# A change to a kernel

A Trainium2 kernel in raw Bass. Each change is traced through the code before it is run; then its result is given, and at the end why.

## The inputs

From the reference program:

~~~python
D_MODEL = 1024
BATCH = 1
SEQ = 512
DEPTH = 1
ATT_HEADS = 8
ATT_HEAD_DIM = 64
ATT_WIDTH = ATT_HEADS * ATT_HEAD_DIM
ROPE_FRACTION_DIV = 4
ATT_ROPE_DIM = ATT_HEAD_DIM // ROPE_FRACTION_DIV
ROPE_THETA = 500000.0
IDX_HEADS = 4
IDX_DIM = 64
IDX_ROPE_DIM = IDX_DIM // ROPE_FRACTION_DIV
TOPK_MAX = 256
Q_BLOCK = 128
RET_HEADS = 4
RET_QK_DIM = 64
RET_V_DIM = 128
RET_QK_WIDTH = RET_HEADS * RET_QK_DIM
RET_V_WIDTH = RET_HEADS * RET_V_DIM
RET_CHUNK = 128
RET_THETA = 10000.0
MIX_WIDTH = ATT_WIDTH + RET_V_WIDTH
SPLITS = (ATT_WIDTH, ATT_WIDTH, ATT_WIDTH, ATT_WIDTH,
          IDX_HEADS * IDX_DIM, IDX_DIM, IDX_HEADS,
          RET_QK_WIDTH, RET_QK_WIDTH, RET_V_WIDTH, RET_V_WIDTH)
IN_WIDTH = 4 * ATT_WIDTH + IDX_HEADS * IDX_DIM + IDX_DIM + IDX_HEADS + 2 * RET_QK_WIDTH + 2 * RET_V_WIDTH
EPS = 1e-6
kernel_name = "hymba_dsa_retention_gated_layer"
_drawn_inputs = setup_inputs
def setup_inputs(seed: int = 0) -> dict:
    key = jax.random.key(seed)
    kx, kg, kin, kout, kf = jax.random.split(key, 5)
    x = jax.random.normal(kx, (BATCH, SEQ, D_MODEL), jnp.float32)
    norm_gain = 1.0 + 0.02 * jax.random.normal(kg, (DEPTH, D_MODEL), jnp.float32)
    w_in = jax.random.normal(kin, (DEPTH, D_MODEL, IN_WIDTH), jnp.float32) * (D_MODEL ** -0.5)
    w_out = jax.random.normal(kout, (DEPTH, MIX_WIDTH, D_MODEL), jnp.float32) * (MIX_WIDTH ** -0.5)
    final_gain = 1.0 + 0.02 * jax.random.normal(kf, (D_MODEL,), jnp.float32)
    return {"x": x, "norm_gain": norm_gain, "w_in": w_in, "w_out": w_out, "final_gain": final_gain}
def setup_inputs(seed=0):
    import zlib
    import numpy as np
    out = dict(_drawn_inputs(seed))
    spreads = {}
    factors = {'norm_gain': 2.987, 'final_gain': 2.874}
    for name, (base, spread) in spreads.items():
        noise = np.random.default_rng([zlib.crc32(name.encode()), seed]).standard_normal(out[name].shape)
        drawn = base * np.exp(spread * noise) if base else spread * noise
        out[name] = __import__('jax').numpy.asarray(drawn.astype(out[name].dtype))
    for name, factor in factors.items():
        out[name] = (out[name] * factor).astype(out[name].dtype)
    return out
~~~

## The kernel

This version passes the check below. Parts that the changes do not touch are left out, as marked.

~~~python
from contextlib import ExitStack
import numpy as np
import concourse.bass as bass
from concourse import mybir
F32 = mybir.dt.float32
F32R = mybir.dt.float32r
ALU = mybir.AluOpType
ACT = mybir.ActivationFunctionType
P = 128
SEQ, D_MODEL = 512, 1024
MT = SEQ // P
KT = D_MODEL // P
HEADS, HD = 8, 64
ATT_W = HEADS * HD
IDX_HEADS, IDX_DIM = 4, 64
ROPE_HALF = HD // 4 // 2
ROPE_THETA = 500000.0
TOPK = min(256, SEQ // 4)
RH, RQK, RV = 4, 64, 128
RET_THETA = 10000.0
RET_HALF = RQK // 2
EPS = 1e-6
MASKED = -1e30
TAKEN = -3e38
NEVER = -2e38
IDX_W = IDX_HEADS * IDX_DIM + IDX_DIM + IDX_HEADS
BASE = 4 * ATT_W
CHUNKS = [("idx", BASE, IDX_W), ("q", 0, ATT_W), ("k", ATT_W, ATT_W), ("v", 2 * ATT_W, ATT_W),
          ("ret_qk", BASE + IDX_W, 2 * RH * RQK),
          ("ret_v", BASE + IDX_W + 2 * RH * RQK, RH * RV),
          ("att_gate", 3 * ATT_W, ATT_W),
          ("ret_gate", BASE + IDX_W + 2 * RH * RQK + RH * RV, RH * RV)]
NCH = len(CHUNKS)
CW = 512
OUT_CH = D_MODEL // CW
KH = KT // 2
KQ = 2
QS = KT // KQ
UNITS = QS * (NCH + OUT_CH)
RAW, RING = 3, 6
GROUPS = NCH * MT
OUT_PIECES = [(m, n * CW, CW) for n in range(OUT_CH) for m in range(MT)]
OUT_PIECES[-1:] = [(MT - 1, D_MODEL - CW + w, CW // 2) for w in (0, CW // 2)]
OUT_GROUPS = len(OUT_PIECES)
LEFT = 5 * P
C_V, C_RQK, C_RV, C_AG, C_RG = 3, 4, 5, 6, 7
ATT0 = MT * C_RQK
PAIRS = HEADS // 2
VISITS = [(b, (2 * i, 2 * i + 1), ATT0 + PAIRS * b + 2 * i + 1) for b in range(2) for i in range(PAIRS // 2)]
VISITS += [(b, (p,), ATT0 + PAIRS * b + p) for b in range(2, MT) for p in range(PAIRS)]
NV = len(VISITS)
VISIT_AT = {slot: v for v, (_, _, slot) in enumerate(VISITS)}
HEADS_TO = [sum(2 * len(pairs) for _, pairs, _ in VISITS[:v]) for v in range(NV + 1)]
VISITS_TO = [sum(block < b for block, _, _ in VISITS) for b in range(MT + 1)]
RET0 = MT * C_AG
STASHED = 2
TOPK0 = 6
ROUNDS = TOPK // 8
WARM_UP = 9
BY_K = 2
TAB_WIDTHS = [("att_cos", MT * ROPE_HALF), ("att_sin", MT * 2 * ROPE_HALF),
              ("ret_cos", MT * RET_HALF), ("ret_sin", MT * 2 * RET_HALF), ("decay", RH * P),
              ("xi", 2 * P), ("zeta", RH), ("g_chunk", 2), ("causal", P)]
TAB, TAB_W = {}, 0
for name, width in TAB_WIDTHS:
    TAB[name] = (TAB_W, TAB_W + width)
    TAB_W += width
TAB_EARLY = TAB["att_sin"][1]
IDX_ROW = 6 * IDX_DIM + IDX_HEADS
NORM = KT
FIRST_ROW = SEQ + IDX_W
def tables():
    t = np.zeros((P, TAB_W), np.float32)
    def put(name, a):
        lo, hi = TAB[name]
        t[:, lo:hi] = np.asarray(a, np.float32).reshape(P, hi - lo)
    def rope(half, theta):
        inv = np.float32(1.0) / (np.float32(theta) ** (np.arange(half, dtype=np.float32) / np.float32(half)))
        ang = (np.arange(SEQ, dtype=np.float32)[:, None] * inv[None, :]).astype(np.float32).astype(np.float64)
        c = np.cos(ang).reshape(MT, P, half).transpose(1, 0, 2)
        s = np.sin(ang).reshape(MT, P, half).transpose(1, 0, 2)
        return c, np.stack([-s, s], axis=2)
# ... lines 83 to 97 left out
def first_chunk(x, norm_gain, w_in):
    x = x[0].reshape(SEQ, KT, P).transpose(2, 1, 0)
    w = w_in[0][:, BASE:BASE + IDX_W].reshape(KT, P, IDX_W).transpose(1, 0, 2)
    both = np.concatenate([x, w], axis=2).reshape(P, KT * FIRST_ROW)
    return np.concatenate([norm_gain[0].reshape(KT, P).T, both], axis=1)
def unit_source(u, w_in, w_out):
    c = u // QS
    if c < NCH:
        _, c0, w = CHUNKS[c]
        src = w_in[0]
    else:
        c0, w, src = CW * (c - NCH), CW, w_out[0]
    k0 = KQ * (u % QS)
    return src[k0 * P:(k0 + KQ) * P, c0:c0 + w].rearrange("(k p) c -> p k c", p=P), w
def splits_at(slot):
    u = QS * (slot // MT + 1)
    units = {0: [u], 1: [u + 1], 3: [u + 2, u + 3]}
    return [x for x in units.get(slot % MT, []) if x < UNITS]
def visits_before_mix(m):
    return sum(slot + 1 < GROUPS - 1 + m for _, _, slot in VISITS)
def block_split_at(slot):
    if slot == ATT0 - 3:
        return 0
    v = VISIT_AT.get(slot)
    return VISITS[v][0] + 1 if v is not None and v + 1 < NV and VISITS[v + 1][0] != VISITS[v][0] else None
def visit_heads(v):
    b, pairs, _ = VISITS[v]
    return [(2 * p + hh, hh, slice(i * CW // 2, i * CW // 2 + (b + 1) * P)) for hh in range(2) for i, p in enumerate(pairs)]
def heads_through(v, hh):
    return HEADS_TO[v] + (hh + 1) * len(VISITS[v][1])
def rounds_at(slot):
    done = 0
    for g in range(TOPK0, slot + 1):
        n = min(4 if g <= 9 else 3 if g <= 15 else 2, ROUNDS * (MT - 1) - done)
        done += n
    return range(done - n, done) if slot >= TOPK0 else range(0)
def transposed(g):
    c = g // MT
    if g < 0 or g >= GROUPS or c not in (0, 1, 2, C_RQK):
        return None
    return g if c < 3 else g - MT
def hymba_layer(nc, x, w_in, w_out, final_gain, table, first, out):
    with ExitStack() as ctx:
        def sb(name, shape, dt=F32):
            return ctx.enter_context(nc.sbuf_tensor(name, shape, dt))
        def sem(name):
            return ctx.enter_context(nc.semaphore(name))
# ... lines 145 to 147 left out
        xT_hi = sb("xT_hi", [P, KT, SEQ], F32R)
        xT_lo = sb("xT_lo", [P, KT, SEQ], F32R)
        w_raw = sb("w_raw", [P, RAW, KQ * CW])
        w_hi = sb("w_hi", [P, RING, KQ * CW], F32R)
        w_lo = sb("w_lo", [P, RING, KQ * CW], F32R)
        with nc.sbuf_tensor("k_stack", [P, HEADS, SEQ], F32R) as k_stack:
            pass
        x_h = sb("x_h", [P, MT, D_MODEL])
        h_out = x_h
        qT = sb("qT", [P, PAIRS, SEQ])
        with nc.sbuf_tensor("idx_z", [P, MT, IDX_ROW], F32) as idx_z:
            w_idx = idx_z[:, :, 6 * IDX_DIM:IDX_ROW]
        q_hl = sb("q_hl", [P, HEADS, P], F32R)
        q_lh = sb("q_lh", [P, HEADS, P], F32R)
        with nc.sbuf_tensor("idx_stack", [P, IDX_HEADS + 2, SEQ], F32R) as idx_stack:
            idx_q, idx_kh, idx_kl = idx_stack[:, 0:IDX_HEADS, :], idx_stack[:, IDX_HEADS, :], idx_stack[:, IDX_HEADS + 1, :]
        retT = sb("retT", [P, 6, SEQ])
        qrT, krT, qxT = retT[:, 0:2, :], retT[:, 2:4, :], retT[:, 4:6, :]
        v_att = sb("v_att", [P, MT, ATT_W])
        v_ret = sb("v_ret", [P, MT, RH * RV])
        kz = sb("kz", [P, MT - 1, RH * RQK])
        zt = sb("zt", [P, 2, CW])
        keys = [None] + [sb(f"keys{b}", [P, (b + 1) * P]) for b in range(1, MT)]
        top8 = sb("top8", [P, 8])
        work = sb("work", [P, 4, SEQ])
        prob_odd = sb("prob_odd", [P, 2, SEQ])
        probs = [work[:, 0:2, :], prob_odd[:, :, :]]
        probT = work[:, 2:4, :]
        mix = sb("mix", [P, MT, 2 * ATT_W])
        attT = mix[:, :, 0:ATT_W]
        first_in = [t[:, :, :].rearrange("p m c -> p (m c)") for t in (mix, x_h)]
        gain = first_in[0][:, 0:NORM]
        first_k = [first_in[k // KH][:, lo:lo + FIRST_ROW]
                   for k in range(KT) for lo in [(NORM if k < KH else 0) + (k % KH) * FIRST_ROW]]
        xT_raw = [t[:, 0:SEQ] for t in first_k]
        x_rows = [v_ret[:, 0:2, :], v_ret[:, 2:4, :], v_att[:, 0:2, :], v_att[:, 2:4, :]]
        x_rows = [t.rearrange("p a c -> p (a c)") for t in x_rows]
        th = sb("th", [P, CW])
        tmp = sb("tmp", [P, CW])
        rope_a, rope_b = th, tmp
        st_sb = sb("st_sb", [P, RH * P])
        q_pad = sb("q_pad", [P, 2, 2, P])
        half_rstd_row = sb("half_rstd_row", [P, SEQ])
        state = zt[:, :, :].rearrange("p n (a e) -> p n a e", a=2)
        small = sb("small", [P, 104])
        squares = [half.rearrange("p a c -> p (a c)") for half in (work[:, 0:2, :], work[:, 2:4, :])]
        ssq, rstd, half_rstd = small[:, 8:12], small[:, 12:16], small[:, 16:20]
        row_max = small[:, 0:4]
        neg_max = small[:, 4:8]
        den = small[:, 24:40].rearrange("p (b h) -> p b h", b=2)
        rden = small[:, 40:48].rearrange("p (s h) -> p s h", s=2)
        ret_ms, ret_r, rcoef = small[:, 56:60], small[:, 60:64], small[:, 64:68]
        out_ms, out_ms1, out_rstd = small[:, 92:92 + OUT_GROUPS], small[:, 76:80], small[:, 80:84]
        minus_half, ms_eps = small[:, 84:88], small[:, 88:92]
        x_again = retT[:, 0:4, :]
        fgain = retT[:, 4:6, :].rearrange("p a c -> p (a c)")
        bank = [ctx.enter_context(nc.psum_tensor(f"bank{i}", [P, 512], F32)) for i in range(8)]
        proj_ps, score_ps, trans_ps, att_ps, mid_ps = bank[0:2], bank[2:4], bank[4:6], bank[6], bank[7]
        idx_ps = bank[2:6]
        def sems(names):
            return [sem(n) for n in names.split()]
        tab_early_in, tab_in, fgain_in, left_stored, right_stored = sems(
            "tab_early_in tab_in fgain_in left_stored right_stored")
        first_in_k = [sem(f"first_in_k{k}") for k in range(KQ * BY_K)]
        rows_in = [sem(f"rows_in{m}") for m in range(MT)]
        first_unit_in = [None] * BY_K + [sem(f"first_unit_in{u}") for u in range(BY_K, QS)]
        raw_in = [sem(f"raw_in{i}") for i in range(RAW)]
        again_in = [sem(f"again_in{i}") for i in range(4)]
        warm_up_zero, ident_zero, ident_done, warmed, minus_half_done = sems(
            "warm_up_zero ident_zero ident_done warmed minus_half_done")
        xhi_done, xlo_done = sems("xhi_done xlo_done")
        whi_first = [sem(f"whi_first{u}") for u in range(BY_K)]
        wlo_first = [sem(f"wlo_first{u}") for u in range(BY_K)]
        sq_act, sq_dve, rstd_done, hrstd_done = sems("sq_act sq_dve rstd_done hrstd_done")
        whi_done, wlo_done, w_used, proj_done, z_done, z_scaled = sems(
            "whi_done wlo_done w_used proj_done z_done z_scaled")
        rope_step, rope_done, rope_dve_step, rope_dve_done, t_done, t_evac, kz_done, qx_done = sems("rope_step rope_done rope_dve_step rope_dve_done t_done t_evac kz_done qx_done")
        idx_lo_done, idx_mm, relu_done, score_step, round_step, mask_done = sems(
            "idx_lo_done idx_mm relu_done score_step round_step mask_done")
        klo_done, q_hi_done, q_rest_done, q_lo_done, qk_done, max_done, negmax_done, exp_done = sems(
            "klo_done q_hi_done q_rest_done q_lo_done qk_done max_done negmax_done exp_done")
        rden_done, p_scaled = sems("rden_done p_scaled")
        pt_done, pt_evac, pv_done, y_stashed, att_mixed = sems(
            "pt_done pt_evac pv_done y_stashed att_mixed")
        tanh_done, rgate_done, az_done, agate_done = sems("tanh_done rgate_done az_done agate_done")
        rstd_spread, rstd_turned, rstd_row_done = sems("rstd_spread rstd_turned rstd_row_done")
# ... lines 234 to 240 left out
        def T(name):
            lo, hi = TAB[name]
            return tab[:, lo:hi]
        def z_bank(g):
            return bank[g] if g < MT else proj_ps[g % 2]
        def idx_cols(m):
            return slice(0 if m else IDX_HEADS * IDX_DIM, IDX_W if m else (IDX_HEADS + 1) * IDX_DIM)
        def idx_t_ps(m):
            return bank[(4, 5, 6, 3)[m]]
        def ring_slot(u):
            return (u - QS) % RAW, (u - QS) // RAW + 1
        def raw_unit(u):
            w = unit_source(u, w_in, w_out)[1]
            if u < QS:
                lo = (NORM if KQ * u < KH else 0) + KQ * u % KH * FIRST_ROW
                both = first_in[KQ * u // KH][:, lo:lo + KQ * FIRST_ROW]
                return both.rearrange("p (k c) -> p k c", k=KQ)[:, :, SEQ:]
            return w_raw[:, ring_slot(u)[0], :].rearrange("p (k c) -> p k c", k=KQ)[:, :, 0:w]
        def split_unit(t, u):
            w = unit_source(u, w_in, w_out)[1]
            return t[:, u % RING, :].rearrange("p (k c) -> p k c", k=KQ)[:, :, 0:w]
        def index_rope(pair, a, b):
            ms, heads = slice(2 * pair, 2 * pair + 2), IDX_HEADS + 2
            z = idx_z[:, ms, 0:heads * HD].rearrange("p m (h d) -> p m h d", h=heads)
            ta, tb = (t[:, 0:2 * heads * 2 * ROPE_HALF].rearrange("p (m h d) -> p m h d", m=2, h=heads) for t in (a, b))
            cos = T("att_cos").rearrange("p (m h e) -> p m h e", m=MT, h=1)[:, ms, :, :].broadcast_to([P, 2, heads, ROPE_HALF])
            sin = T("att_sin").rearrange("p (m h d) -> p m h d", m=MT, h=1)[:, ms, :, :].broadcast_to([P, 2, heads, 2 * ROPE_HALF])
            return ta, tb, z, cos, sin
        def rope_halves(x):
            return slice(ROPE_HALF * x, ROPE_HALF * (x + 1)), slice(ROPE_HALF * (1 - x), ROPE_HALF * (2 - x))
        block = ctx.enter_context(nc.Block())
        def cols(b):
            return (b + 1) * P
        @block.sync
        def _(sp):
            def load_unit(u):
                if u >= QS + RAW:
                    sp.wait_ge(wlo_done, u - RAW + 1)
                sp.dma_start(raw_unit(u), unit_source(u, w_in, w_out)[0]).then_inc(raw_in[ring_slot(u)[0]], 16)
            def load_rows(m):
                sp.dma_start(x_rows[m], x[0, m * P:(m + 1) * P, :]).then_inc(rows_in[m], 16)
# ... lines 282 to 302 left out
            sp.wait_ge(ret_mm, MT)
            sp.dma_start(x_again[:, 0, :], x[0, 0:P, 0:CW]).then_inc(again_in[0], 16)
            sp.dma_start(fgain, final_gain.rearrange("(a d) -> a d", a=1).broadcast_to([P, D_MODEL])).then_inc(fgain_in, 16)
            for i in range(1, OUT_CH * MT):
                n, m = i // MT, i % MT
                if i >= 4:
                    sp.wait_ge(h_gained, i - 3)
                    sp.wait_ge(h_sq, i - 3)
                sp.dma_start(x_again[:, i % 4, :], x[0, m * P:(m + 1) * P, n * CW:(n + 1) * CW]).then_inc(again_in[i % 4], 16)
            for m in range(MT):
                sp.wait_ge(left_ready, m + 1)
# ... lines 314 to 317 left out
        def _(pe):
# ... lines 319 to 321 left out
            def first_products(u, kk):
                k = KQ * u + kk
                pe.wait_ge(xhi_done, k + 1)
                if u < BY_K and kk == 0:
                    pe.wait_ge(whi_first[u], 1)
                else:
# ... lines 328 to 332 left out
                for m in range(MT):
                    pe.matmul(z_bank(m)[:, idx_cols(m)], xT_lo[:, k, m * P:(m + 1) * P], split_unit(w_hi, u)[:, kk, idx_cols(m)],
                              start=False, stop=False)
                if u < BY_K and kk == 0:
                    pe.wait_ge(wlo_first[u], 1)
                else:
# ... lines 339 to 343 left out
            def last_products(u, m):
                o, t, c = z_bank(m)[:, idx_cols(m)], slice(m * P, (m + 1) * P), idx_cols(m)
                for kk in range(KQ):
                    k = KQ * u + kk
                    pe.matmul(o, xT_hi[:, k, t], split_unit(w_hi, u)[:, kk, c], start=False, stop=False)
                    pe.matmul(o, xT_hi[:, k, t], split_unit(w_lo, u)[:, kk, c], start=False, stop=False)
                    mm = pe.matmul(o, xT_lo[:, k, t], split_unit(w_hi, u)[:, kk, c], start=False, stop=k == KT - 1)
                mm.then_inc(proj_done, 1)
            def proj(g, q):
                if g < GROUPS:
                    c, m, c0, w = g // MT, g % MT, 0, CHUNKS[g // MT][2]
                else:
                    m, c0, w = OUT_PIECES[g - GROUPS]
                    c, c0 = NCH + c0 // CW, c0 % CW
                u = QS * c + q
                if q == 0:
                    if MT <= g < MT + 2:
                        pe.wait_ge(z_done, g - MT + 1)
                    elif MT + 2 <= g < MT * C_AG + 2:
                        pe.wait_ge(z_done, g - 1)
                    elif MT * C_AG + 2 <= g < MT * C_RG + 2:
                        pe.wait_ge(az_done, g - 2 - MT * C_AG + 1)
                    elif MT * C_RG + 2 <= g < GROUPS + 2:
                        pe.wait_ge(rgate_done, g - 2 - MT * C_RG + 1)
                    elif g >= GROUPS + 2:
                        pe.wait_ge(h_added, g - 2 - GROUPS + 1)
                    if g >= GROUPS:
# ... lines 371 to 376 left out
                for kk in range(KQ):
# ... lines 378 to 380 left out
                    if c == C_AG:
                        e = slice(m * P, (m + 1) * P)
                        pe.matmul(o, hi[:, kk, e], xT_hi[:, k, :], start=first, stop=False)
                        pe.matmul(o, lo[:, kk, e], xT_hi[:, k, :], start=False, stop=False)
# ... lines 385 to 389 left out
                if q == QS - 1:
                    mm.then_inc(proj_done, 1)
                elif m == MT - 1:
                    mm.then_inc(w_used, 1)
            def transpose_group(g):
                i = transposed(g)
                if i is None:
                    return
                pe.wait_ge(rope_done, i + 1)
                if i > MT:
                    pe.wait_ge(t_evac, i)
                if i == 3 * MT:
                    pe.wait_ge(rstd_row_done, 1)
                if 2 * MT < i <= 3 * MT:
                    pe.wait_ge(klo_done, i - 2 * MT)
                for j in range(4):
                    mm = pe.transpose(mid_ps[:, j * P:(j + 1) * P], zt[:, g % 2, j * P:(j + 1) * P], ident)
                mm.then_inc(t_done, 1)
            def transpose_index(m):
                if m == 0:
                    pe.wait_ge(ident_done, 1)
                    pe.wait_ge(rope_done, MT)
                if m == 2:
                    pe.wait_ge(z_scaled, MT)
                for j in range(0 if m else 2, 3):
                    mm = pe.transpose(idx_t_ps(m)[:, j * P:(j + 1) * P], idx_z[:, m, j * P:(j + 1) * P], ident)
                mm.then_inc(t_done, 1)
            def index_logits(b):
                if b == 1:
                    pe.wait_ge(idx_lo_done, MT)
                for h in range(IDX_HEADS):
                    n = IDX_HEADS * (b - 1) + h
                    if n >= IDX_HEADS:
                        pe.wait_ge(relu_done, n - IDX_HEADS + 1)
                    else:
                        pe.wait_ge(z_done, MT)
                    q, o = idx_q[:, h, b * P:(b + 1) * P], idx_ps[h][:, 0:cols(b)]
                    pe.matmul(o, q, idx_kh[:, 0:cols(b)], start=True, stop=False)
                    pe.matmul(o, q, idx_kl[:, 0:cols(b)], start=False, stop=True).then_inc(idx_mm, 1)
            def turn_rstd():
                pe.wait_ge(rstd_spread, 1)
                pe.wait_ge(t_evac, 3 * MT)
                pe.wait_ge(klo_done, MT)
                for m in range(MT):
                    mm = pe.transpose(mid_ps[:, m * P:(m + 1) * P], half_rstd_row[:, m * P:(m + 1) * P], ident)
                mm.then_inc(rstd_turned, 1)
            def values(v):
                b, pairs, _ = VISITS[v]
                if v == VISITS_TO[b] and 1 <= b <= STASHED:
                    pe.wait_ge(y_stashed, b)
                elif v == VISITS_TO[b] and b > STASHED:
                    pe.wait_ge(att_mixed, b)
                pe.wait_ge(pt_evac, 2 * v + 2)
                for i, p in enumerate(pairs):
                    for j in range(b + 1):
                        k = slice(i * CW // 2 + j * P, i * CW // 2 + (j + 1) * P)
                        for hh in range(2):
                            h = 2 * p + hh
                            mm = pe.matmul(att_ps[64 * hh:64 * hh + 64, p * P:(p + 1) * P], v_att[:, j, h * HD:(h + 1) * HD],
                                           probT[:, hh, k], start=(j == 0), stop=(j == b))
                mm.then_inc(pv_done, 1)
            def transpose_probs(v):
                b, pairs, _ = VISITS[v]
                for hh in range(2):
                    pe.wait_ge(p_scaled, heads_through(v, hh))
                    if v >= 1:
                        pe.wait_ge(pt_evac, 2 * v + hh - 1)
                    for m in range(MT):
                        if hh and v == visits_before_mix(m):
                            pe.wait_ge(ret_lo_done, m + 1)
                    for i in range(len(pairs)):
                        for j in range(b + 1):
                            k = slice(i * CW // 2 + j * P, i * CW // 2 + (j + 1) * P)
                            mm = pe.transpose(trans_ps[hh][:, k], probs[v % 2][:, hh, k], ident)
                    mm.then_inc(pt_done, 1)
            def scores(v):
                b = VISITS[v][0]
                pe.wait_ge(klo_done, MT)
                pe.wait_ge(q_lo_done, b + 1)
                pe.wait_ge(q_rest_done, b + 1)
                for h, hh, k in visit_heads(v):
                    if v == 0:
                        pe.wait_ge(relu_done, IDX_HEADS * (MT - 1))
                    else:
                        pe.wait_ge(max_done, heads_through(v - 1, hh))
                    o = score_ps[hh][:, k]
                    pe.matmul(o, q_hl[:, h, :], k_stack[:, h, 0:cols(b)], start=True, stop=False)
                    pe.matmul(o, q_lh[:, h, :], k_stack[:, h, 0:cols(b)], start=False, stop=True).then_inc(qk_done, 1)
            def ret_scores(n):
                pe.wait_ge(t_evac, 4 * MT)
                pe.wait_ge(q_padded, 2 * (n + 1))
                if n >= 1:
                    pe.wait_ge(y_ret_psum, n)
                for p in range(2):
                    mm = pe.matmul(mid_ps[:, 2 * p * P:2 * (p + 1) * P], krT[:, p, n * P:(n + 1) * P],
                                   q_pad[:, p, :, :], start=True, stop=True)
                mm.then_inc(st_mm, 1)
            def ret_kv(n):
                pe.wait_ge(st_evac, n + 1)
                pe.wait_ge(kz_done, n + 1)
                for h in range(RH):
                    r = 64 * (h % 2)
                    mm = pe.matmul(mid_ps[r:r + 64, (h // 2) * RV:(h // 2 + 1) * RV],
                                   kz[:, n, h * RQK:(h + 1) * RQK], v_ret[:, n, h * RV:(h + 1) * RV],
                                   start=True, stop=True)
                mm.then_inc(kv_mm, 1)
            def ret_out(n):
                pe.wait_ge(st_evac, n + 1)
                pe.wait_ge(state_step, RH * min(n + 1, MT - 1))
                for p in range(2):
                    if n:
                        pe.matmul(mid_ps[:, 2 * p * RV:2 * (p + 1) * RV], qxT[:, p, n * P:(n + 1) * P],
                                  state[:, (n - 1) % 2, p, :], start=True, stop=False)
                    for h in (2 * p, 2 * p + 1):
                        mm = pe.matmul(mid_ps[:, h * RV:(h + 1) * RV], st_sb[:, h * P:(h + 1) * P],
                                       v_ret[:, n, h * RV:(h + 1) * RV], start=(n == 0), stop=(n == 0 or h % 2 == 1))
                mm.then_inc(ret_mm, 1)
            def transpose_mix(m):
                pe.wait_ge(ret_mixed, m + 1)
                pe.wait_ge(pt_evac, 2 * visits_before_mix(m))
                if m >= 1:
                    pe.wait_ge(ret_lo_done, m)
                for j in range(KH):
                    e = ATT_W + j * P
                    mm = pe.transpose(trans_ps[1][:, j * P:(j + 1) * P], mix[:, m, e:e + P], ident)
                mm.then_inc(mixT_mm, 1)
            for u in range(QS - 1):
# ... lines 517 to 519 left out
            pe.wait_ge(wlo_done, QS)
            for m in range(MT):
                last_products(QS - 1, m)
            for g in range(MT, GROUPS + OUT_GROUPS):
                proj(g, 0)
                proj(g, 1)
                if g == MT + 1:
                    transpose_index(0)
                    transpose_index(1)
                if g >= RET0 + 1 and (g - RET0) % 2 == 1 and (g - RET0) // 2 < MT - 1:
                    ret_kv((g - RET0) // 2)
                if 0 <= g - (GROUPS - 1) < MT:
                    transpose_mix(g - (GROUPS - 1))
                if g >= MT + 2:
                    transpose_group(g - 2)
                if g == ATT0 - 1:
                    turn_rstd()
                if MT + 2 <= g <= 2 * MT:
                    index_logits(g - MT - 1)
                proj(g, 2)
                proj(g, 3)
                if g == MT + 1:
                    transpose_index(2)
                    transpose_index(3)
                retention = RET0 <= g < RET0 + 2 * MT
                if g in VISIT_AT:
                    scores(VISIT_AT[g])
                if g - 2 in VISIT_AT:
                    values(VISIT_AT[g - 2])
                if retention and (g - RET0) % 2 == 0:
                    ret_scores((g - RET0) // 2)
                if g - 1 in VISIT_AT:
                    transpose_probs(VISIT_AT[g - 1])
                if retention and (g - RET0) % 2:
                    n = (g - RET0) // 2
                    if n == 1:
                        pe.wait_ge(qx_done, MT - 1)
                    ret_out(n)
        @block.scalar
        def _(act):
            def split_hi(u):
                if u >= QS:
                    act.wait_ge(raw_in[ring_slot(u)[0]], 16 * ring_slot(u)[1])
                if u >= RING:
                    c, q = (u - RING) // QS, (u - RING) % QS
                    if q == QS - 1:
                        act.wait_ge(proj_done, MT * (c + 1))
                    else:
                        act.wait_ge(w_used, (QS - 1) * c + q + 1)
                act.activation(split_unit(w_hi, u), raw_unit(u), ACT.Copy).then_inc(whi_done, 1)
            def x_hi(k):
                act.activation(xT_hi[:, k, :], xT_raw[k], ACT.Copy, scale=gain[:, k:k + 1]).then_inc(xhi_done, 1)
            def square_x(m):
                act.wait_ge(rows_in[m], 16)
                if m:
                    act.wait_ge(sq_act, m - 1)
                act.activation(squares[0], x_rows[m], ACT.Square, scale=D_MODEL ** -0.5,
                               accum_out=ssq[:, m:m + 1]).then_inc(sq_act, 1)
            act.wait_ge(ident_done, 1)
            act.activation(half_rstd_row[:, 0:1], ident[:, 0:1], ACT.Exp).then_inc(warmed, 1)
            def first_hi(u, kk):
                act.activation(split_unit(w_hi, u)[:, kk, :], raw_unit(u)[:, kk, :], ACT.Copy).then_inc(whi_done if kk else whi_first[u], 1)
# ... lines 582 to 592 left out
            def project_out(g):
                c, m = g // MT, g % MT
                act.wait_ge(proj_done, g + 1)
                if c == 0:
# ... lines 597 to 602 left out
                    return
                if c == 1 and m % 2 == 0:
                    act.wait_ge(hrstd_done, m // 2 + 1)
                src = z_bank(g)
                scale = rstd[:, m:m + 1]
                i = transposed(g)
                if i is not None:
                    if i >= MT + 2:
                        act.wait_ge(t_done, i - 1)
                    if i >= 3 * MT + 2:
                        act.wait_ge(kz_done, i - 3 * MT - 1)
                    act.activation(zt[:, g % 2, :], src[:, :], ACT.Copy, scale=scale).then_inc(z_done, 1)
                elif c in (C_V, C_RV):
                    dst = (v_att if c == C_V else v_ret)[:, m, :]
                    act.activation(dst, src[:, :], ACT.Copy, scale=scale).then_inc(z_done, 1)
                else:
                    i = g - MT * C_AG
                    if i > MT:
                        act.wait_ge(rgate_done, i - MT)
                    elif i:
                        act.wait_ge(agate_done, i)
                    else:
# ... lines 625 to 628 left out
                    else:
                        act.activation(th[:, :], src[:, :], ACT.Tanh, scale=half_rstd[:, m:m + 1]).then_inc(tanh_done, 1)
            def transposed_out(g):
                i = transposed(g)
                if i is None:
                    return
                c, m = g // MT, g % MT
                t = slice(m * P, (m + 1) * P)
                act.wait_ge(t_done, i + 1)
                if c == 0:
# ... lines 639 to 650 left out
                if i == 3 * MT:
                    act.wait_ge(idx_mm, IDX_HEADS * (MT - 1))
                src = mid_ps[:, :].rearrange("p (a t) -> p a t", a=4)
                dst = {1: qT, C_RQK: retT[:, 0:4, :]}[c][:, :, t]
                act.activation(dst, src, ACT.Copy).then_inc(t_evac, 1)
            def relus(b):
                for h in range(IDX_HEADS):
                    n = IDX_HEADS * (b - 1) + h
                    act.wait_ge(idx_mm, n + 1)
                    if b >= 2:
                        act.wait_ge(score_step, 5 * (b - 2) + h + 1)
                    act.activation(work[:, h, 0:cols(b)], idx_ps[h][:, 0:cols(b)], ACT.Relu).then_inc(relu_done, 1)
            def round_q(b, dst, r, hh):
                return act.activation(dst[r:r + 64, hh::2, :], qT[64 * hh:64 * hh + 64, :, b * P:(b + 1) * P], ACT.Copy)
            def block_q_hi(b):
                if b:
                    act.wait_ge(qk_done, HEADS * b)
                round_q(b, q_hl, 0, 0)
                round_q(b, q_lh, 64, 1).then_inc(q_hi_done, 1)
            def block_q_rest(b):
                round_q(b, q_hl, 0, 1)
                round_q(b, q_lh, 64, 0).then_inc(q_rest_done, 1)
            def exps(v):
                b = VISITS[v][0]
                act.wait_ge(negmax_done, v + 1)
                if v == VISITS_TO[b] and b >= 2:
                    act.wait_ge(rden_done, VISITS_TO[b - 1])
                for i, (h, hh, k) in enumerate(visit_heads(v)):
                    pr = probs[v % 2][:, hh, k]
                    act.activation(pr, pr, ACT.Exp, bias=neg_max[:, i:i + 1], scale=HD ** -0.5,
                                   accum_out=den[:, b % 2, h:h + 1]).then_inc(exp_done, 1)
            def scale_probs(v):
                act.wait_ge(rden_done, v + 1)
                for h, hh, k in visit_heads(v):
                    pr, i = probs[v % 2][:, hh, k], h - 2 * VISITS[v][1][0]
                    act.activation(pr, pr, ACT.Copy, scale=rden[:, v % 2, i:i + 1]).then_inc(p_scaled, 1)
            def stash_y(b):
                act.wait_ge(pv_done, VISITS_TO[b + 1])
                act.wait_ge(q_lo_done, b + 1)
                act.activation(qT[:, :, b * P:(b + 1) * P], att_ps[:, :].rearrange("p (a t) -> p a t", a=PAIRS),
                               ACT.Copy).then_inc(y_stashed, 1)
            def probT_out(v):
                b, pairs, _ = VISITS[v]
                for hh in range(2):
                    act.wait_ge(pt_done, 2 * v + hh + 1)
                    if v >= 1:
                        act.wait_ge(pv_done, v)
                    elif hh == 0:
                        act.wait_ge(score_step, 5 * (MT - 1))
                    if len(pairs) == 1:
                        dst, src = probT[:, hh, 0:cols(b)], trans_ps[hh][:, 0:cols(b)]
                    else:
                        dst, src = (t.rearrange("p (i c) -> p i c", i=2)[:, :, 0:cols(b)]
                                    for t in (probT[:, hh, :], trans_ps[hh][:, :]))
                    act.activation(dst, src, ACT.Copy).then_inc(pt_evac, 1)
            def ret_squares(n):
                act.wait_ge(ret_mm, n + 1)
                for h in range(RH):
                    if h == 0 and n:
                        act.wait_ge(ret_step, 3 * n)
                        act.wait_ge(ret_sq, RH * n)
                    act.activation(st_sb[:, h * RV:(h + 1) * RV], mid_ps[:, h * RV:(h + 1) * RV], ACT.Square, scale=RV ** -0.5,
                                   accum_out=ret_ms[:, h:h + 1]).then_inc(ret_sq, 1)
            def att_hi(m):
                t = slice(m * P, (m + 1) * P)
                act.wait_ge(proj_done, GROUPS - MT + m + 1)
                act.wait_ge(att_mixed, m + 1)
                act.activation(xT_hi[:, 0:KH, t], attT[:, :, t], ACT.Copy).then_inc(att_hi_done, 1)
            def ret_hi(m):
                act.wait_ge(proj_done, GROUPS - MT + m + 1)
                act.wait_ge(mixT_mm, m + 1)
                act.activation(xT_hi[:, KH:KT, m * P:(m + 1) * P], trans_ps[1][:, :].rearrange("p (k t) -> p k t", k=KH),
                               ACT.Copy).then_inc(ret_hi_done, 1)
            def rstd_row():
                act.wait_ge(rstd_turned, 1)
                act.activation(half_rstd_row[:, :], mid_ps[:, :], ACT.Copy).then_inc(rstd_row_done, 1)
            split_hi(QS)
            split_hi(QS + 1)
            project_out(0)
            square_x(0)
            project_out(1)
# ... lines 732 to 737 left out
            for g in range(MT, GROUPS + OUT_GROUPS):
# ... lines 739 to 759 left out
                if next_block is not None:
                    block_q_hi(next_block)
                if g in VISIT_AT:
                    exps(VISIT_AT[g])
                if next_block is not None:
                    block_q_rest(next_block)
                if g - 1 in VISIT_AT:
                    probT_out(VISIT_AT[g - 1])
                if RET0 <= g < RET0 + 2 * MT and (g - RET0) % 2 == 1:
                    ret_squares((g - RET0) // 2)
                for b in range(STASHED):
                    if VISIT_AT.get(g - 2) == VISITS_TO[b + 1] - 1:
                        stash_y(b)
                if g in VISIT_AT:
                    scale_probs(VISIT_AT[g])
                if g - (GROUPS - 2) == MT - 1:
                    att_hi(MT - 1)
                if g >= GROUPS:
# ... lines 778 to 784 left out
                    complete = c0 + w == D_MODEL
                    tile, c0 = c0 // CW * MT + m, c0 % CW
                    if i < OUT_GROUPS - 1:
                        act.activation(st_sb[:, 0:w], x_again[:, tile % 4, c0:c0 + w], ACT.Square,
# ... lines 789 to 797 left out
        def _(pool):
            step = 0
            def xi_times_q(m):
                t = slice(m * P, (m + 1) * P)
                pool.wait_ge(t_evac, 3 * MT + m + 1)
                pool.tensor_tensor(qxT[:, :, t], qrT[:, :, t], T("xi").rearrange("p (a t) -> p a t", a=2),
                                   ALU.mult).then_inc(qx_done, 1)
            def chain(ins):
                nonlocal step
                step += 1
                ins.then_inc(rope_step, 1)
                return step
            def rsqrt(out, ms, eps_at, done, count, more=None):
                n = ms.shape[1]
                if more is None:
                    pool.tensor_scalar(eps_at, ms, EPS, None, ALU.add).then_inc(done, 1)
                else:
                    pool.tensor_scalar(eps_at, ms, more, EPS, ALU.add, ALU.add).then_inc(done, 1)
                pool.wait_ge(done, count + 1)
                pool.tensor_tensor(out, eps_at, minus_half[:, 0:n], ALU.pow).then_inc(done, 1)
                pool.wait_ge(done, count + 2)
# ... lines 819 to 822 left out
            pool.memset(q_pad[:, :, :, :], 0.0).then_inc(q_pad_zeroed, 1)
            pool.memset(idx_z[:, 0, 0:IDX_HEADS * IDX_DIM], 0.0).then_inc(idx_z_zeroed, 1)
            pool.memset(minus_half, -0.5).then_inc(minus_half_done, 1)
            pool.wait_ge(minus_half_done, 1)
            def x_rstd(pair):
                pool.wait_ge(sq_act, 2 * pair + 1)
                pool.wait_ge(sq_dve, 1)
                c = slice(2 * pair, 2 * pair + 2)
                rsqrt(rstd[:, c], ssq[:, c], ms_eps[:, c], rstd_done, 2 * pair)
                pool.tensor_scalar(half_rstd[:, c], rstd[:, c], 0.5, None, ALU.mult).then_inc(hrstd_done, 1)
# ... lines 833 to 843 left out
            for g in range(MT, GROUPS):
# ... lines 845 to 869 left out
                for s in range(2):
                    if i == 4 * MT - 1 and s:
                        pool.wait_ge(q_lo_done, 2)
                    chain(pool.tensor_tensor(ta[:, :, s, :], z[:, :, s, :], cos, ALU.mult))
                    last = chain(pool.tensor_tensor(tb[:, :, s, :], z[:, :, 1 - s, :],
# ... lines 875 to 888 left out
            def pad_q(n):
                if n:
                    pool.wait_ge(st_mm, n)
                else:
                    pool.wait_ge(q_pad_zeroed, 1)
                    pool.wait_ge(qx_done, MT - 1)
                for hh in range(2):
                    if hh:
                        pool.wait_ge(q_padded, 2 * n + 1)
                    r = slice(64 * hh, 64 * hh + 64)
                    pool.tensor_copy(q_pad[r, :, hh, :], qrT[r, :, n * P:(n + 1) * P]).then_inc(q_padded, 1)
                pool.wait_ge(q_padded, 2 * n + 2)
# ... lines 901 to 923 left out
        def _(dve):
            def split_lo(u):
                dve.wait_ge(whi_done, u + 1)
                dve.tensor_tensor(split_unit(w_lo, u), raw_unit(u), split_unit(w_hi, u).bitcast(F32),
                                  ALU.subtract).then_inc(wlo_done, 1)
            dve.memset(th[:, 0:P], 0.0).then_inc(warm_up_zero, 1)
            def x_lo(k):
                dve.wait_ge(xhi_done, k + 1)
                dve.scalar_tensor_tensor(out=xT_lo[:, k, :], in0=xT_raw[k], scalar=gain[:, k:k + 1],
                                         in1=xT_hi[:, k, :].bitcast(F32), op0=ALU.mult,
                                         op1=ALU.subtract).then_inc(xlo_done, 1)
            def square_x(m):
                dve.wait_ge(rows_in[m], 16)
                dve.tensor_tensor_reduce(out=squares[1], in0=x_rows[m], in1=x_rows[m], scale=1.0 / D_MODEL,
                                         scalar=0.0, op0=ALU.mult, op1=ALU.add, accum_out=ssq[:, m:m + 1]).then_inc(sq_dve, 1)
            def scale_z(m):
                dve.wait_ge(z_done, m + 1)
                dve.wait_ge(hrstd_done, m // 2 + 1)
                z = idx_z[:, m, idx_cols(m).start:IDX_ROW if m else 6 * IDX_DIM]
                dve.tensor_scalar(z, z, rstd[:, m:m + 1], None, ALU.mult).then_inc(z_scaled, 1)
            def first_lo(u, kk):
                if kk:
                    dve.wait_ge(whi_done, u + 1)
                else:
                    dve.wait_ge(whi_first[u], 1)
                dve.tensor_tensor(split_unit(w_lo, u)[:, kk, :], raw_unit(u)[:, kk, :],
                                  split_unit(w_hi, u)[:, kk, :].bitcast(F32), ALU.subtract).then_inc(wlo_done if kk else wlo_first[u], 1)
# ... lines 951 to 965 left out
            split_lo(QS + 3)
            ta, tb, z, cos, sin = index_rope(1, st_sb[:, 0:CW // 2], st_sb[:, CW // 2:CW])
            dve.wait_ge(tab_early_in, 16)
            dve.wait_ge(z_done, MT)
# ... lines 970 to 978 left out
            def index_lo(m):
                t, ps = slice(m * P, (m + 1) * P), idx_t_ps(m)
                dve.wait_ge(t_evac, m + 1)
                for hh in range(2 if m else 0):
                    dve.tensor_tensor(idx_q[64:128, hh::2, t], ps[64 * hh:64 * hh + 64, 0:2 * P].rearrange(
                        "p (a t) -> p a t", a=2), idx_q[0:64, hh::2, t].bitcast(F32), ALU.subtract)
                dve.tensor_tensor(idx_kl[:, t], ps[:, 2 * P:3 * P], idx_kh[:, t].bitcast(F32),
                                  ALU.subtract).then_inc(idx_lo_done, 1)
            def key_lo(m):
                t = slice(m * P, (m + 1) * P)
                dve.wait_ge(t_evac, 2 * MT + m + 1)
                for hh in range(2):
                    ins = dve.tensor_tensor(k_stack[64:128, hh::2, t], mid_ps[64 * hh:64 * hh + 64, :].rearrange(
                        "p (a t) -> p a t", a=PAIRS), k_stack[0:64, hh::2, t].bitcast(F32), ALU.subtract)
                ins.then_inc(klo_done, 1)
            def block_q_lo(b):
                dve.wait_ge(q_hi_done, b + 1)
                for hh in range(2):
                    for dst, r in ((q_hl, 64), (q_lh, 0)):
                        upper = (q_hl[0:64, 0::2, :], q_lh[64:128, 1::2, :])[hh]
                        ins = dve.tensor_tensor(dst[r:r + 64, hh::2, :], qT[64 * hh:64 * hh + 64, :, b * P:(b + 1) * P],
                                                upper.bitcast(F32), ALU.subtract)
                ins.then_inc(q_lo_done, 1)
            def index_scores(b):
                dve.wait_ge(z_scaled, b + 1)
                for h in range(IDX_HEADS):
                    dve.wait_ge(relu_done, IDX_HEADS * (b - 1) + h + 1)
                    src, w = work[:, h, 0:cols(b)], w_idx[:, b, h:h + 1]
                    if h == 0:
                        ins = dve.tensor_scalar(keys[b][:, :], src, w, None, ALU.mult)
                    else:
                        dve.wait_ge(score_step, 5 * (b - 1) + h)
                        ins = dve.scalar_tensor_tensor(out=keys[b][:, :], in0=src, scalar=w, in1=keys[b][:, :],
                                                       op0=ALU.mult, op1=ALU.add)
                    ins.then_inc(score_step, 1)
# ... lines 1014 to 1017 left out
            def topk_round(r):
                b = 1 + r // ROUNDS
                dve.wait_ge(round_step, 2 * r) if r else None
                dve.wait_ge(score_step, 5 * b)
                dve.max(top8[:, :], keys[b][:, :]).then_inc(round_step, 1)
                dve.wait_ge(round_step, 2 * r + 1)
                dve.match_replace(keys[b][:, :], top8[:, :], keys[b][:, :], TAKEN).then_inc(round_step, 1)
                if r % ROUNDS == ROUNDS - 1:
                    dve.wait_ge(round_step, 2 * r + 2)
                    dve.tensor_scalar(keys[b][:, :], keys[b][:, :], NEVER, MASKED, ALU.is_gt, ALU.mult).then_inc(mask_done, 1)
            def masked_max(v):
                b = VISITS[v][0]
                dve.wait_ge(mask_done, b) if b else None
                if v:
                    dve.wait_ge(negmax_done, v)
                    dve.wait_ge(exp_done, HEADS_TO[v])
                if v >= 2:
                    dve.wait_ge(pt_done, 2 * (v - 1))
                for i, (h, hh, k) in enumerate(visit_heads(v)):
                    dve.wait_ge(qk_done, heads_through(v, hh))
                    mask = keys[b][:, :] if b else T("causal")
# ... lines 1039 to 1044 left out
            def att_z(n):
                g = MT * C_AG + n
                dve.wait_ge(proj_done, g + 1)
                dve.wait_ge(rstd_row_done, 1)
                dve.tensor_tensor(attT[:, n, :], proj_ps[g % 2][:, :], half_rstd_row[:, :], ALU.mult).then_inc(az_done, 1)
            def att_gate(n):
                dve.wait_ge(tanh_done, n + 1)
                dve.scalar_tensor_tensor(out=attT[:, n, :], in0=th[:, :], scalar=1.0, in1=attT[:, n, :], op0=ALU.add,
                                         op1=ALU.mult).then_inc(agate_done, 1)
            def ret_gate(m):
                dve.wait_ge(tanh_done, MT + m + 1)
                straight = m == MT - 1
                half = mix[:, m, ATT_W:2 * ATT_W]
                if not straight and tmp_last_read[0]:
                    dve.wait_ge(*tmp_last_read[0])
                dve.scalar_tensor_tensor(out=half if straight else tmp[:, :], in0=th[:, :], scalar=1.0,
# ... lines 1061 to 1067 left out
            def reciprocal(v):
                b, pairs, _ = VISITS[v]
                n, h = 2 * len(pairs), 2 * pairs[0]
                dve.wait_ge(exp_done, HEADS_TO[v + 1])
                if v >= 2:
                    dve.wait_ge(p_scaled, HEADS_TO[v - 1])
                dve.reciprocal(rden[:, v % 2, 0:n], den[:, b % 2, h:h + n]).then_inc(rden_done, 1)
            def attention_out(b):
                if b == 0:
                    dve.wait_ge(agate_done, MT)
                t = slice(b * P, (b + 1) * P)
                if b < STASHED:
                    dve.wait_ge(y_stashed, b + 1)
                    y = qT[:, :, t]
                else:
                    dve.wait_ge(pv_done, VISITS_TO[b + 1])
                    y = att_ps[:, :].rearrange("p (a t) -> p a t", a=PAIRS)
                dve.tensor_tensor(attT[:, :, t], y, attT[:, :, t], ALU.mult).then_inc(att_mixed, 1)
            def decayed(n):
                dve.wait_ge(st_mm, n + 1)
                if n:
                    dve.wait_ge(ret_mm, n)
                dve.tensor_tensor(st_sb[:, :], mid_ps[:, :], T("decay"), ALU.mult).then_inc(st_evac, 1)
# ... lines 1091 to 1121 left out
            def att_lo(m):
                t = slice(m * P, (m + 1) * P)
                dve.wait_ge(att_hi_done, m + 1)
                dve.tensor_tensor(xT_lo[:, 0:KH, t], attT[:, :, t], xT_hi[:, 0:KH, t].bitcast(F32),
                                  ALU.subtract).then_inc(att_lo_done, 1)
            def ret_lo(m):
                t = slice(m * P, (m + 1) * P)
                dve.wait_ge(ret_hi_done, m + 1)
                dve.tensor_tensor(xT_lo[:, KH:KT, t], trans_ps[1][:, :].rearrange("p (k t) -> p k t", k=KH),
                                  xT_hi[:, KH:KT, t].bitcast(F32), ALU.subtract).then_inc(ret_lo_done, 1)
# ... lines 1132 to 1148 left out
            def normalise(m, i):
                dve.wait_ge(h_gained, i + 1)
                dve.wait_ge(h_step, 2 * m + 2)
                w = slice(0, LEFT)
                dve.tensor_scalar(h_out[:, m, w], h_out[:, m, w], out_rstd[:, m:m + 1], None, ALU.mult).then_inc(left_ready, 1)
# ... lines 1154 to 1200 left out
_INS = ["x", "w_in", "w_out", "final_gain"]
def kernel(**inputs):
# ... lines 1203 to 1208 left out
    args = [nc.dram_tensor(f"in_{n}", a.shape, mybir.dt.from_np(a.dtype), kind="ExternalInput").ap()
            for n, a in arrays.items()]
    out = nc.dram_tensor("out", (1, SEQ, D_MODEL), F32, kind="ExternalOutput").ap()
# ... lines 1212 to 1215 left out
~~~

## The check

Each version is built for the chip and then run in the instruction-level simulator with its race detector on. The run must end, and the outputs must be finite and agree with the reference within bounds. A version can fail by a data race, a semaphore race, a deadlock, NaN or inf, wrong values, a read of memory that it has not written, or a refusal by the build. The simulator fills memory that was never written with NaN and refuses most reads of bytes that still belong to an earlier tile.

## Change 1, to the kernel above

~~~diff
--- before.py
+++ after.py
@@ -51,6 +51,10 @@
 NV = len(VISITS)
 VISIT_AT = {slot: v for v, (_, _, slot) in enumerate(VISITS)}
 HEADS_TO = [sum(2 * len(pairs) for _, pairs, _ in VISITS[:v]) for v in range(NV + 1)]
+JOINED = 6
+VALUES_AT = {}
+for v, (_, _, slot) in enumerate(VISITS):
+    VALUES_AT.setdefault(slot + (3 if v >= JOINED and v % 2 == 0 else 2), []).append(v)
 VISITS_TO = [sum(block < b for block, _, _ in VISITS) for b in range(MT + 1)]
 RET0 = MT * C_AG
 STASHED = 2
@@ -172,7 +176,10 @@
         work = sb("work", [P, 4, SEQ])
         prob_odd = sb("prob_odd", [P, 2, SEQ])
         probs = [work[:, 0:2, :], prob_odd[:, :, :]]
-        probT = work[:, 2:4, :]
+        probT = [work[:, 2 + hh, :].rearrange("p (j t) -> p j t", j=MT) for hh in range(2)]
+        probT_odd = [qT[:, :, (2 + hh) * P:(3 + hh) * P] for hh in range(2)]
+        def prob_turned(v):
+            return probT_odd if v >= JOINED and v % 2 else probT
         mix = sb("mix", [P, MT, 2 * ATT_W])
         attT = mix[:, :, 0:ATT_W]
         first_in = [t[:, :, :].rearrange("p m c -> p (m c)") for t in (mix, x_h)]
@@ -415,8 +422,7 @@
                     mm = pe.transpose(idx_t_ps(m)[:, j * P:(j + 1) * P], idx_z[:, m, j * P:(j + 1) * P], ident)
                 mm.then_inc(t_done, 1)
             def index_logits(b):
-                if b == 1:
-                    pe.wait_ge(idx_lo_done, MT)
+                pe.wait_ge(idx_lo_done, b + 1)
                 for h in range(IDX_HEADS):
                     n = IDX_HEADS * (b - 1) + h
                     if n >= IDX_HEADS:
@@ -442,11 +448,10 @@
                 pe.wait_ge(pt_evac, 2 * v + 2)
                 for i, p in enumerate(pairs):
                     for j in range(b + 1):
-                        k = slice(i * CW // 2 + j * P, i * CW // 2 + (j + 1) * P)
                         for hh in range(2):
                             h = 2 * p + hh
                             mm = pe.matmul(att_ps[64 * hh:64 * hh + 64, p * P:(p + 1) * P], v_att[:, j, h * HD:(h + 1) * HD],
-                                           probT[:, hh, k], start=(j == 0), stop=(j == b))
+                                           prob_turned(v)[hh][:, 2 * i + j, :], start=(j == 0), stop=(j == b))
                 mm.then_inc(pv_done, 1)
             def transpose_probs(v):
                 b, pairs, _ = VISITS[v]
@@ -544,8 +549,8 @@
                 retention = RET0 <= g < RET0 + 2 * MT
                 if g in VISIT_AT:
                     scores(VISIT_AT[g])
-                if g - 2 in VISIT_AT:
-                    values(VISIT_AT[g - 2])
+                for v in VALUES_AT.get(g, []):
+                    values(v)
                 if retention and (g - RET0) % 2 == 0:
                     ret_scores((g - RET0) // 2)
                 if g - 1 in VISIT_AT:
@@ -693,15 +698,19 @@
                 b, pairs, _ = VISITS[v]
                 for hh in range(2):
                     act.wait_ge(pt_done, 2 * v + hh + 1)
-                    if v >= 1:
+                    if v == JOINED + 1:
+                        act.wait_ge(q_lo_done, MT)
+                    elif v >= JOINED + 2:
+                        act.wait_ge(pv_done, v - 1)
+                    elif v >= 1:
                         act.wait_ge(pv_done, v)
                     elif hh == 0:
                         act.wait_ge(score_step, 5 * (MT - 1))
+                    dst, src = prob_turned(v)[hh], trans_ps[hh][:, :].rearrange("p (j t) -> p j t", j=MT)
                     if len(pairs) == 1:
-                        dst, src = probT[:, hh, 0:cols(b)], trans_ps[hh][:, 0:cols(b)]
+                        dst, src = (t[:, 0:b + 1, :] for t in (dst, src))
                     else:
-                        dst, src = (t.rearrange("p (i c) -> p i c", i=2)[:, :, 0:cols(b)]
-                                    for t in (probT[:, hh, :], trans_ps[hh][:, :]))
+                        dst, src = (t.rearrange("p (i j) t -> p i j t", i=2)[:, :, 0:b + 1, :] for t in (dst, src))
                     act.activation(dst, src, ACT.Copy).then_inc(pt_evac, 1)
             def ret_squares(n):
                 act.wait_ge(ret_mm, n + 1)
~~~

### Trace

1. The hunks in order.
 - Constants: `JOINED = 6`, and `VALUES_AT` maps a PE slot to the visits whose `values` run there.
 - Buffers: `probT` becomes two `[P, 4, 128]` views of `work[:, 2:4]`. `probT_odd` is two views of `qT` columns 256:512. `prob_turned(v)` chooses between them.
 - `index_logits(b)`: the wait `idx_lo_done >= MT`, made once at b == 1, becomes `idx_lo_done >= b + 1` on every b.
 - `values`: the moving operand is `prob_turned(v)[hh][:, 2 * i + j, :]`.
 - PE loop: `values` is issued from `VALUES_AT`.
 - `probT_out`: new waits for v >= 7, and new destination and source views.

2. Slots. ATT0 is 16. The visits sit at 17, 19, 21, 23 (blocks 0 and 1), 24..27 (block 2, v = 4..7) and 28..31 (block 3, v = 8..11). `VALUES_AT` gives v0:19, v1:21, v2:23, v3:25, v4:26, v5:27, v6 and v7:29, v8 and v9:31, v10 and v11:33. All twelve are below GROUPS + OUT_GROUPS = 41 and in ascending order, so `pv_done` still counts visits.

3. Views. For paired visits the old column was i*256 + j*128, and the new index 2i + j times 128 is the same. For single visits (b = 2, 3), i = 0 and j reaches 3. In `qT[:, :, (2 + hh) * P:(3 + hh) * P]` the second axis has PAIRS = 4 entries, enough for j = 3. `(i j) t -> i j t` cut to `0:b + 1` copies two runs of b + 1 blocks for b = 0 or 1. ACT reads PSUM and writes F32 SBUF, which is legal.

4. Is `qT[:, :, 256:512]` free when v = 7 writes it? Its readers are `round_q` and `block_q_lo` for blocks 2 and 3. `stash_y` and `attention_out` touch `qT` only for b < 2, columns 0:256. `block_split_at(27)` is 3, so the block 3 split is at slot 27. `probT_out(7)` at slot 28 waits for `q_lo_done >= 4`, which covers the DVE reads and, through `q_hi_done`, the first ACT reads. The reads in `block_q_rest(3)` are covered too. PE's `scores(8)` waits for `q_rest_done >= 4` before `transpose_probs(7)` raises `pt_done` to 15, and `probT_out(7)` waits for that. This also shows the new wait creates no cycle, because `scores(8)` already needs `q_lo_done >= 4`.

5. Reuse of both destinations. v = 6 waits for `pv_done >= 6`, so values 0..5 are done. v = 8 waits for 7, so `values(6)`, the last reader of `work`, is done. v = 9 waits for 8, covering `values(7)` on `qT`. v = 10 waits for 9 and v = 11 for 10, which cover the readers 8 and 9. Each reader also waits for `pt_evac >= 2 * v + 2` before reading.

6. Could the delayed values deadlock? At slot 29 PE issues values 6 and 7 (`pt_evac` 14 and 16), then `transpose_probs(8)`. ACT's `probT_out(8)` needs `pv_done` 7, already issued ahead of that transpose. `values(8)` at slot 31 waits for `att_mixed >= 3`, which `attention_out(2)` raises after `pv_done >= 8`, reached at slot 29 as before. At slot 33 v10 needs `pt_evac` 22 and v11 needs 24, from ACT slots 31 and 32. ACT slot 31 needs `pv_done` 9, from `values(8)` at PE slot 31. No cycle appears.

7. Weakened wait, data side. `index_logits(b)` reads `idx_q` block b and `idx_kh`, `idx_kl` columns 0:cols(b), hence blocks 0..b. `index_lo(m)` waits for `t_evac >= m + 1` and then raises `idx_lo_done`. With m ascending, b + 1 increments cover exactly those blocks. The SBUF operands are ready.

8. Weakened wait, bank side. `idx_ps = bank[2:6]`, so `index_logits(1)` writes banks 2, 3, 4, 5 for h = 0..3. `idx_t_ps` is `bank[(4, 5, 6, 3)[m]]`, so the turned index rows for m = 0, 1, 2, 3 lie in banks 4, 5, 6, 3. The wait `idx_lo_done >= 2` releases banks 4 and 5. Bank 6 is not written by the logits. What releases bank 3?

9. Bank 3 is filled by `transpose_index(3)` at the end of slot 5. DVE's `index_lo(3)` reads its columns 0:256 and 256:384 after `t_evac >= 4`. The h = 1 logits matmul at slot 6 writes columns 0:256 of it with `start=True`. Only the fourth `idx_lo_done` increment reports that read finished, and the old wait for MT = 4 asked for it.

10. Other PE waits between the two:
 - `proj(6, 0)` waits for `z_done >= 5`, a projection evacuation on ACT, not a DVE read.
 - Any wait in `proj` for weight splits concerns chunk 1 units 4..7. Slot 4 already consumed those units, before `transpose_index(3)`.
 - `transpose_group(4)` waits for `rope_done >= 5`. Its `i > MT` test is false for i = 4, so `t_evac` is not waited for.
 - In `index_logits(1)`, n = 1 takes the `z_done >= MT` branch, already satisfied.
 None of these depends on `index_lo(3)` in the printed lines. The Pool and DVE loop lines are left out, and an indirect edge through `rope_done` cannot be read there. No printed wait other than `index_logits` uses `idx_lo_done`.

11. The write and the read are therefore unordered, on the same bank, quadrants and bytes. The two projection quarters issued between them give time, not ordering. The Trainium skill's PSUM page says a TensorE write and a VectorE access to one bank and quadrant at once is a collision, and that PSUM has to be guarded by semaphore per bank. If the overwrite won, `idx_kl` and `idx_q` for block 3 would be wrong as well, but the missing order is met first.

12. Weighing. The `qT` reuse and joined visits close on `q_lo_done`, `q_rest_done` and the `pv_done` counts. The relaxed index wait leaves bank 3 unguarded: the slot 6 logits matmul against `index_lo(3)`. This does not depend on data, and a detector that follows ordering should report it. The forecast is a data race on PSUM bank 3, with some doubt left by the hidden lines.

Verdict before the run: it fails with a data race (chance of passing: 14 in 100).

### Result

The version failed with a data race.

~~~text
PsumBankConflict: PSUM bank conflict (core 0): PE WRITE(bank3) and the earlier Activation READ(bank3) both use PSUM bank 3, partitions 0-31, and nothing orders them: the earlier instruction is Activation instruction #43 and engine PE is only synchronized with Activation instructions through #36.
Prior Instruction I-2049 : ACT Activation out=[dt.float32r@idx_stack_set+2432:[[3072, 128], [1, 128]]] in=[dt.float32@bank3_set+256:[[512, 128], [1, 128]], 0, 1, 0] func=ActivationFunctionType.Copy  update:S[t_evac]++1
Current Instruction I-391 :  PE Matmult wait:S[z_done]>=4 out=[dt.float32@bank3_set:[[512, 128], [1, 256]]] in=[dt.float32r@idx_stack_set+2048:[[3072, 128], [1, 256]], dt.float32r@idx_stack_set+640:[[3072, 128], [1, 128]]] start_tensor_calc=True stop_tensor_calc=False tile_size=(128, 128) tile_position=(0, 0) 
~~~

## Trying a fix

Step 9 found this overwrite. The message pairs I-391, the h = 1 logits matmul into `bank3`, with ACT's read I-2049 of that bank's columns 256:384. PE knows ACT only through #36, not #43. Waiting for `idx_lo_done >= MT` at n = 1 covers both readers.

~~~diff
--- before.py
+++ after.py
@@ -426,4 +426,6 @@
                 for h in range(IDX_HEADS):
                     n = IDX_HEADS * (b - 1) + h
+                    if n == 1:
+                        pe.wait_ge(idx_lo_done, MT)
                     if n >= IDX_HEADS:
                         pe.wait_ge(relu_done, n - IDX_HEADS + 1)
~~~

`index_lo(3)` waits for `t_evac >= 4` before its increment, so the new wait orders ACT's and DVE's reads before the bank 3 write. Head 0 uses bank 2 and keeps the early start; heads 2 and 3 follow in banks 4 and 5. The count is the original one, raised without needing any logits, so no cycle appears. The remaining risk is a fault in the joined visits or the `qT` reuse that the early stop hid; their printed waits close, so a pass is expected. Chance of passing: 90 in 100.

The patched version passed the check.

The run confirms that a wait for `idx_lo_done >= MT` ahead of head 1 orders the bank 3 write, and that no hidden fault fails this check; it was not run on a chip. The patch cures the fault. It gives up part of the relaxation: heads 2 and 3, whose banks 4 and 5 are released earlier, queue behind head 1. Reordering the banks in `idx_ps` so that bank 3 falls to the last head, with the new wait moved to that head, would be another mend. The reordering alone would not order the write.

## Why change 1 failed

The rule is that a matmul may write a PSUM bank only when every earlier access by another engine to the same bank and partition quadrant is ordered first, whichever columns each touches; it is in the message and in the Trainium skill's PSUM page. The pair in the message shares no bytes: ACT reads columns 256:384 and the matmul writes columns 0:256. Before the change, `idx_lo_done >= MT` kept the write to bank 3 behind both readers: `index_lo(3)` reads it, and waits for `t_evac >= 4` first. On a chip nothing holds the failing version's write back either: an overlap is a collision with wrong reads, and an early overwrite, which covers columns 0:256, loses block 3's query data but not the key columns 256:384.

The trace in hindsight. Steps 8 to 10 decided it. One side remark is false: step 11 says that an overwrite would also spoil `idx_kl` for block 3, but `index_lo(3)` takes it from columns 256:384 of bank 3, and the slot 6 write covers only columns 0:256, which feed `idx_q`. The trace named only DVE's `index_lo(3)` as the reader; the message names the ACT evacuation, unordered through the same lost wait. Step 10 left open an edge through `rope_done` in unprinted lines; the message settles this for the ACT read. The message does not name the DVE pair, but it settles that one as well: `index_lo(3)` waits for `t_evac >= 4`, which covers that ACT read, so a PE ordered after `index_lo(3)` would be ordered after the ACT read too. The shared `qT` and the joined visits of steps 4 to 6 remain in the patched version, whose pass supports their closure under this check.

To carry over. When a wait for a whole series is relaxed to a per-block count, list every PSUM bank the waiting matmuls write, in whatever columns, as well as the data they read, and find which count releases each bank from all its readers, including those covered only transitively.
